# A change to a kernel

A Trainium2 kernel in raw Bass. Each change is traced through the code before it is run; then its result is given, and at the end why.

## The inputs

From the reference program:

~~~python
D_MODEL = 1024
BATCH = 1
SEQ = 512
DEPTH = 2
MLA_HEADS = 8
MLA_Q_LORA = 256
MLA_KV_LORA = 128
MLA_NOPE = 64
MLA_ROPE = 32
MLA_V = 64
MLA_WIDTH = MLA_HEADS * MLA_V
DIFF_HEADS = 4
DIFF_HEAD_DIM = 64
DIFF_WIDTH = DIFF_HEADS * 2 * DIFF_HEAD_DIM
DIFF_ROT = DIFF_HEAD_DIM // 4
ROPE_THETA = 500000.0
Q_BLOCK = 128
DEEPNORM_ALPHA = (2 * DEPTH) ** 0.25
DEEPNORM_BETA = (8 * DEPTH) ** -0.25
LN_EPS = 1e-5
RMS_EPS = 1e-6
IN_SPLITS = (MLA_Q_LORA, MLA_KV_LORA, MLA_ROPE, MLA_WIDTH,
             DIFF_WIDTH, DIFF_WIDTH, DIFF_WIDTH, DIFF_WIDTH, 2 * D_MODEL)
IN_COLS = sum(IN_SPLITS)
SSM_WIDTH = 512
SSM_GROUP = 16
SSM_GROUPS = SSM_WIDTH // SSM_GROUP
SSM_STATE = 64
LOG_DT_MIN = math.log(1e-3)
LOG_DT_MAX = math.log(1e-1)
ATTN_HEADS = 8
HEAD_DIM = 64
ATTN_WIDTH = ATTN_HEADS * HEAD_DIM
D_FF = 2816
FFN_RES = 0.5
N_SUB = 3
IN_WIDTH = SSM_WIDTH + 3 * ATTN_WIDTH + ATTN_HEADS + 2 * D_MODEL
_drawn_inputs = setup_inputs
def setup_inputs(seed=0):
    out = dict(first_inputs(seed))
    for name, value in second_inputs(seed + 1).items():
        if name != "x":
            out[name + "_2"] = value
    return out
def setup_inputs(seed=0):
    import zlib
    import numpy as np
    out = dict(_drawn_inputs(seed))
    spreads = {}
    factors = {'g_q': 8.0,
     'w_q_up': 3.417,
     'g_kv': 8.0,
     'w_kv_up': 3.075,
     'diff_lambda': 2.829,
     'g_diff': 8.0,
     'w_branch_a': 3.06,
     'b_merge': 8.0,
     'mod_b_2': 2.9,
     'norm_pre_2': 4.306,
     'norm_post_2': 5.621,
     'ssm_a_re_2': 200.0,
     'ssm_a_im_2': 65.64,
     'ssm_log_dt_2': 80.832,
     'ssm_b_re_2': 118.52,
     'ssm_b_im_2': 114.736,
     'ssm_c_re_2': 126.632,
     'ssm_c_im_2': 125.856}
    for name, (base, spread) in spreads.items():
        noise = np.random.default_rng([zlib.crc32(name.encode()), seed]).standard_normal(out[name].shape)
        drawn = base * np.exp(spread * noise) if base else spread * noise
        out[name] = __import__('jax').numpy.asarray(drawn.astype(out[name].dtype))
    for name, factor in factors.items():
        out[name] = (out[name] * factor).astype(out[name].dtype)
    return out
~~~

## The kernel

This version passes the check below. Parts that the changes do not touch are left out, as marked.

~~~python
import math
import numpy as np
import concourse.bass as bass
from concourse import mybir
from contextlib import ExitStack
F32 = mybir.dt.float32
F32R = mybir.dt.float32r
ALU = mybir.AluOpType
ACT = mybir.ActivationFunctionType
AX = mybir.AxisListType
P = 128
D = 1024
T = 512
DEPTH = 2
KT = D // P
TT = T // P
HA, QL, KVL, NOPE, ROPE, VH = 8, 256, 128, 64, 32, 64
# ... lines 18 to 26 left out
C_KR = QL + KVL
C_GA = C_KR + ROPE
C_QD = C_GA + AW
C_KD = C_QD + DW
C_VD = C_KD + DW
C_GB = C_VD + DW
C_G = C_GB + DW
RING = 4
BLK = 1024
SW, SG, SN, SP_ = 512, 16, 16, 64
NG = SW // SG
HF = 8
FF = 2816
FT = FF // P
# ... lines 41 to 43 left out
NSUB = 3
# ... lines 45 to 47 left out
class Count:
    def __init__(self, sem):
        self.sem, self.n = sem, 0
    def mark(self, ins):
        ins.then_inc(self.sem, 1)
        self.n = self.n + 1
    def done(self, eng, ins):
        self.mark(ins)
        eng.wait_ge(self.sem, self.n)
# ... lines 57 to 82 left out
        self.hi = [mem(f"w_hi{s}", [P, BLK], F32R) for s in range(RING)]
# ... lines 84 to 86 left out
        self.hi_done, self.lo_done, self.used = sem("w_hi_done"), sem("w_lo_done"), sem("w_used")
# ... lines 88 to 105 left out
    nc.tensor.matmul(out, wl, xh, start=start, stop=False)
    nc.tensor.matmul(out, wh, xl, start=False, stop=False)
    return nc.tensor.matmul(out, wh, xh, start=False, stop=stop)
# ... lines 109 to 111 left out
def values(nc, pe, ring, b0, xh, xl, out, after=None):
# ... lines 113 to 132 left out
        last = nc.tensor.matmul(out[:, t * P:(t + 1) * P], r[:, t:t + 1].broadcast_to([P, P]), ident, start=True, stop=True)
    return last
def first_block(nc, mem, consts, ring, bank, xT, xh, xl, l, w_in, g_q, w_q_up, g_kv, w_kv_up,
                diff_lambda, g_diff, w_branch_a, w_branch_b, b_merge, w_out, ln_gamma, ln_beta,
                lam_dram, c, mod_w, mod_cols):
    ident, rot_a, rot_d, rope_dram, ones, eps = consts
    ctx = ExitStack()
    sems = []
    def sem(name):
        sems.append(ctx.enter_context(nc.semaphore(name)))
        return sems[-1]
    V_GQ, V_GKV, V_GD, V_BM, V_LG, V_LB, V_C, NV = 0, 2, 3, 4, 20, 28, 36, 44
# ... lines 145 to 160 left out
    VA = mem("VA", [P, TT, AW], F32)
    VD = mem("VD", [P, TT, DW], F32)
    QD = mem("QD", [P, HD, T], F32)
    KD = mem("KD", [P, HD, T], F32)
    SG = mem("SG", [P, 2 * TT, T], F32)
# ... lines 166 to 168 left out
    sq = mem("sq", [P, 3, T], F32, over="PTr1")
# ... lines 170 to 194 left out
    acc = mem("acc", [P, T], F32, over="PTr0")
# ... lines 196 to 198 left out
    evac = [sem(f"evacuated{b}") for b in range(8)]
# ... lines 200 to 209 left out
    s_root, s_spread = sem("root_ready"), sem("root_spread")
    s_ctanh, s_mused, s_mturn = sem("c_tanh"), sem("mod_used"), sem("mod_turned")
    s_mload = [sem(f"mod_load{i}") for i in range(len(mraw))]
    s_dve, s_act = sem("dve_step"), sem("act_step")
    B_QD, B_KD, B_UP, B_VD, B_GA, B_GB, B_F = 4, 8, 12, 16, 20, 24, 28
    B_T = B_F + 3 * NG1
    B_BB = B_T + 3
# ... lines 217 to 247 left out
    FIRST_CH = 20
    slot_of = [i % 5 for i in range(FIRST_CH)] + [5 + i % 3 for i in range(24)] + [3 + i % 5 for i in range(28)]
    before = [max((d for d in range(i) if slot_of[d] == slot_of[i]), default=-1) for i in range(NCH)]
    load_at, at = [], 0
    for i in range(NCH):
        first = B_VD + 2 if before[i] < 0 and i < 3 else B_VD + 9 if before[i] < 0 and i < FIRST_CH else B_GB + 8
        if before[i] < 0 and i > FIRST_CH + 3:
            first = B_BB + 9
        at = max(at, first if before[i] < 0 else chunk_at[before[i]] + 9)
# ... lines 257 to 260 left out
    used, turn = [0] * 8, {}
    def hold(label, b):
        turn[label] = (b, used[b])
        used[b] += 1
# ... lines 265 to 270 left out
    for label, b in (("sum_lat", 4), ("rkr", 6), ("root_q", 5), ("root_kv", 7)):
# ... lines 272 to 315 left out
    for i, label in enumerate(order):
# ... lines 317 to 322 left out
    for i, label in enumerate(order):
# ... lines 324 to 326 left out
    for label, b in ((("mod", NGR - 5), 4), (("mod", NGR - 4), 5), (("out", 4), 6), (("mod", NGR - 3), 7), (("out", 5), 4),
                     (("mod", NGR - 2), 5), (("out", 6), 6), (("out", 7), 7), (("mod", NGR - 1), 4), ("mean", 5), ("var", 6)):
        hold(label, b)
    def free(pe, label):
        b, k = turn[label]
        if k:
            pe.wait_ge(evac[b], k)
        return bank[b]
    def held(label):
        return bank[turn[label][0]]
    def read(ins, label):
        return ins.then_inc(evac[turn[label][0]], 1)
    def wait_read(eng, label):
        b, k = turn[label]
        eng.wait_ge(evac[b], k + 1)
# ... lines 342 to 352 left out
    def _(sp):
        def source(n):
            if n < B_UP:
                first = ([0, P, 2 * P, C_KR - NOPE] + [C_QD + m * P for m in range(4)] + [C_KD + m * P for m in range(4)])[n]
# ... lines 357 to 364 left out
            ap, first = {"ga": (w, C_GA), "gb": (w, C_GB), "g1": (w, C_G), "g2": (w, C_G + D),
                         "ba": (wba, 0), "bb": (wbb, 0), "out": (wo, 0)}[kind]
            return ap[:, :, first + m * P:first + (m + 1) * P]
        def modulation(i):
            slot, first = slot_of[i], i // 4 * 512
# ... lines 370 to 406 left out
    def _(pe):
# ... lines 408 to 410 left out
        def product(out, n, s, kt, x, x_lo, wait=None, m=P):
            wh, wl = weights(n, s)
            for k in range(kt):
                if wait is not None:
                    pe.wait_ge(wait, k + 1)
                c = slice(k * P, k * P + m)
                last = mm3(nc, out, wh[:, c], wl[:, c], x[:, k, :], x_lo[:, k, :], k == 0, k == kt - 1)
            return last
# ... lines 419 to 437 left out
        def swap(i, src, rot, rows=slice(0, P)):
# ... lines 439 to 522 left out
        def attend_a(h, k):
# ... lines 524 to 528 left out
            ins = nc.tensor.matmul(out[r, :], VA[:, k, h * VH:(h + 1) * VH], PTr[h % 2][:, k, :],
# ... lines 530 to 550 left out
        def attend_d(h, k):
# ... lines 552 to 555 left out
            ins = nc.tensor.matmul(out[:, :], VD[:, k, h * P:(h + 1) * P], PTr[h % 2][:, k, :],
# ... lines 557 to 620 left out
        for i, label in enumerate(("mean", "var")):
# ... lines 622 to 631 left out
    def _(act):
        def hi(n):
            if n < B_END:
                split_hi(nc, act, ring, n, n // 4, n % 4, width(n))
        def copy(dst, label, src, scale=1.0):
# ... lines 637 to 653 left out
        for q, dst, b0, scale in (("qd", QD, B_QD, DH ** -0.5), ("kd", KD, B_KD, 1.0)):
# ... lines 655 to 703 left out
        def exp_d(j):
            for m in range(2):
                act.wait_ge(s_nm, NA + 2 * j + m + 1)
                act.wait_ge(s_tr, NA + max(j - 1, 0))
                read(nc.scalar.activation(PX[2 * (j % 2) + m][:, :], held(("sd", j, m))[:, :], ACT.Exp,
                                          bias=nmax[:, 1, 2 * j + m:2 * j + m + 1],
# ... lines 710 to 717 left out
        def gate(n):
# ... lines 719 to 722 left out
            if kind in ("g1", "g2"):
# ... lines 724 to 728 left out
                read(nc.scalar.activation((G2 if kind == "g2" else G1)[m][:, :], held((kind, m))[:, :], ACT.Tanh, scale=0.5,
                                          bias=half_b[:, i:i + 1]), (kind, m))
# ... lines 731 to 758 left out
    def _(dve):
        step = Count(s_dve)
        V = nc.vector
# ... lines 762 to 810 left out
        for i, label in enumerate(("root_q", "root_q", "root_kv")):
            wait_read(dve, ("lat", i))
            dve.wait_ge(s_spread, i // 2 + 1)
            ins = V.scalar_tensor_tensor(cT[:, i, :], cT[:, i, :], vcol[:, V_GQ + i:V_GQ + i + 1],
# ... lines 815 to 831 left out
        def chunk(i):
# ... lines 833 to 835 left out
            for k in range(2):
                w = mraw[slot][:, k * 512:(k + 1) * 512]
                cc = cs[:, 2 * (i % 4) + k:2 * (i % 4) + k + 1]
                if i % 4 == k == 0:
                    ins = V.tensor_scalar(macc[:, :], w, cc, None, ALU.mult)
                else:
                    ins = V.scalar_tensor_tensor(macc[:, :], w, cc, macc[:, :], ALU.mult, ALU.add)
# ... lines 843 to 904 left out
        def taken(n):
            kind, m = filler(n)
            if kind == "gb":
                gated(4 + m)
            if kind == "ba":
                dve.wait_ge(ring.used, n + 1)
                wait_read(dve, ("g1", m))
                label = (kind, m)
                read(V.scalar_tensor_tensor(G1[m][:, :], G1[m][:, :], 1.0, held(label)[:, :], ALU.add, ALU.mult), label)
                wait_read(dve, label)
            if kind == "bb":
                dve.wait_ge(ring.used, n + 1)
                wait_read(dve, ("g2", m))
                label = (kind, m)
                a, b = G1[m], G2[m]
                read(V.scalar_tensor_tensor(b[:, :], b[:, :], 1.0, held(label)[:, :], ALU.add, ALU.mult), label)
                wait_read(dve, label)
                step.done(dve, V.tensor_tensor(a[:, :], a[:, :], b[:, :], ALU.add))
                step.done(dve, V.tensor_scalar(MH[m][:, :], a[:, :], 0.5, None, ALU.mult))
                V.scalar_tensor_tensor(ML[m][:, :], a[:, :], 0.5, MH[m][:, :].bitcast(F32), ALU.mult, ALU.subtract).then_inc(s_m, 1)
                dve.wait_ge(s_m, m + 1)
# ... lines 926 to 988 left out
        at = {}
        def scaled(m):
            step.mark(V.tensor_tensor(xT[:, m, :], xT[:, m, :], lstd[:, :], ALU.mult))
            at[m] = step.n
# ... lines 993 to 1001 left out
    first, last = min(x.num for x in sems), max(x.num for x in sems)
# ... lines 1003 to 1015 left out
def second_block(nc, mem, consts, ring, bank, xT, xh, xl, l, mod_b, norm_pre,
                 norm_post, ffn_w_in, ffn_w_out, mix_w_in, forget_b, a_re, a_im, log_dt, b_re, b_im,
                 c_re, c_im, ssm_d, glu_w, attn_w_out, mix_w_out, mod_cols):
    ident, mask, ones, eps, u_dram, y_dram = consts
    ctx = ExitStack()
    sems = []
    def sem(name):
        sems.append(ctx.enter_context(nc.semaphore(name)))
# ... lines 1024 to 1029 left out
    modc = mem("modc", [P, NSUB, 3, KT], F32)
    pre_s = mem("pre_s", [P, NSUB, KT], F32)
    post_s = mem("post_s", [P, NSUB, KT], F32)
    prow = mem("prow", [P, P], F32)
    pcol = mem("pcol", [P, 3, GP], F32)
    ldt = mem("ldt", [P, 2], F32)
    Br, Bi = mem("Br", [P, GP, SG], F32), mem("Bi", [P, GP, SG], F32)
    fw = mem("fw", [P, KT, HF], F32)
# ... lines 1038 to 1044 stand in the diff
    ident_r, mask_r = mem("ident_r", [P, P], F32R, over="vrow2"), mem("mask_r", [P, P], F32R, over="prow")
    pick = mem("pick", [HF, HF], F32R)
    big = mem.at
# ... lines 1048 to 1053 stand in the diff
    Cr, Ci = mem("Cr", [P, GP, 9, SG], F32), mem("Ci", [P, GP, 9, SG], F32)
    Btr, Bti = mem("Btr", [P, GP, P], F32), mem("Bti", [P, GP, P], F32)
    Mt = mem("Mt", [P, NG, P], F32)
    T1r, T1i = mem("T1r", [P, GP, P], F32), mem("T1i", [P, GP, P], F32)
# ... lines 1058 to 1063 left out
    mem.at = big
# ... lines 1065 to 1082 left out
    VT = mem("VT", [P, TT, SW], F32, over="Cr")
    PTr = [mem(f"PT2{i}", [P, TT, T], F32, over="Btr", skip=i * 16 * T) for i in range(2)]
    OA = mem("OA", [P, 4, T], F32, over="Cr", skip=16 * T)
    oh, ol = mem("oh", [P, 4, T], F32R, over="Btr"), mem("ol", [P, 4, T], F32R, over="Bti")
    MH, ML = mem("MH2", [P, KT, T], F32R, over="QT2"), mem("ML2", [P, KT, T], F32R, over="Cr")
    fl = [mem(f"fl{i}", [HF, T], F32, over="acc2", skip=i * 4 * T) for i in range(2)]
    cum = fl[1]
    cum_h, cum_l = mem("cum_h", [HF, T], F32R, over="fl0"), mem("cum_l", [HF, T], F32R, over="fl1")
    nmax, rsum, rinv = (mem(x, [P, 32], F32, over="PWr", skip=128 * i) for i, x in enumerate(("nm2", "rs2", "ri2")))
# ... lines 1092 to 1103 stand in the diff
        turn[label] = (b, used[b])
        used[b] += 1
    def hold_loop(label, banks, times):
        turn[label] = {b: used[b] for b in banks}
        for b in banks:
# ... lines 1109 to 1118 stand in the diff
    for q in ("u", "k", "q"):
        for t in range(4):
            hold((q, t), t)
    hold("f", 4)
# ... lines 1123 to 1135 left out
        hold(("s", j), j % 3)
        hold(("t", j), 3 + j % 2)
        if j % TT == 0:
            hold(("o", j // TT), 5 + j // TT % 2)
# ... lines 1140 to 1150 stand in the diff
            pe.wait_ge(evac[b], k)
        return bank[b]
    def held(label):
        return bank[turn[label][0]]
    def read(ins, label):
        return ins.then_inc(evac[turn[label][0]], 1)
# ... lines 1157 to 1162 stand in the diff
    B_K, B_Q, B_V, B_MG = B_U + 4, B_U + 8, B_U + 12, B_U + 16
    B_MO = B_MG + 32
    B_END = B_OF[1] + 32
    assert B_MO + 8 == B_IN[1]
    CUT = [0, 6, 12, 17, 22]
# ... lines 1168 to 1179 left out
    def _(sp):
        sp.dma_start(prow[0:GP, :], a_re[bass.ds(l, 1)].rearrange("a (g h) p -> (a g) (h p)", h=2)).then_inc(s["params_in"], 16)
        sp.dma_start(prow[GP:2 * GP, :], a_im[bass.ds(l, 1)].rearrange("a (g h) p -> (a g) (h p)", h=2)).then_inc(s["params_in"], 16)
        sp.dma_start(ldt[2 * GP:3 * GP, :], log_dt[bass.ds(l, 1)].rearrange("a (g h) -> (a g) h", h=2)).then_inc(s["params_in"], 16)
        for dst, ap in ((Br, b_re), (Bi, b_im)):
            sp.dma_start(dst[:, :, :], ap[bass.ds(l, 1)].rearrange("a (g h) p n -> (h p) (a g) n", h=2)).then_inc(s["params_in"], 16)
# ... lines 1186 to 1189 left out
        def ffn(sub):
            def hidden(i):
# ... lines 1192 to 1203 left out
        for first in (M_U, M_K, M_Q):
# ... lines 1205 to 1237 left out
    def _(pe):
# ... lines 1239 to 1241 left out
        def product(out, n, b, kt, x, x_lo, wait=None, off=0, k0=0, total=None, at=0):
            wh, wl = weights(n, b)
            total = total or kt
            for k in range(kt):
                if wait is not None:
                    pe.wait_ge(wait, at + k0 + k + 1)
                cc = slice(off + k * P, off + k * P + P)
                last = mm3(nc, out, wh[:, cc], wl[:, cc], x[:, k0 + k, :], x_lo[:, k0 + k, :],
                           k0 + k == 0, k0 + k == total - 1)
            return last
        def products(labels, n0, x, x_lo, at, banks=None):
            banks = banks or [free(pe, label) for label in labels]
            for k in range(KT):
                pe.wait_ge(s["h_split"], at + k + 1)
                for b in range(4):
                    wh, wl = weights(n0 + b, b) if k == 0 else (ring.hi[b], ring.lo[b])
                    cc = slice(k * P, k * P + P)
# ... lines 1259 to 1278 stand in the diff
                    n = i * 4 + (B_IN[sub] + b)
                    product(bank[b], n, b, KT, xh, xl).then_inc(ring.used, 1)
            for b in range(4):
                if turn[f"in{sub}"][b]:
                    pe.wait_ge(evac[b], turn[f"in{sub}"][b])
# ... lines 1284 to 1299 stand in the diff
        products([("u", t) for t in range(4)], B_U, xh, xl, 8)
        pe.wait_ge(s["c_rows"], 64)
        for i, label in enumerate(("crow_r", "crow_i")):
            out = free(pe, label)
            for t in range(4):
                last = nc.tensor.transpose(out[:, t * P:(t + 1) * P], crow[:, i, t, :, :].rearrange("p d c -> p (d c)"), ident[:, :])
            last.then_inc(s["c_turned"], 1)
        for q, b0 in (("k", B_K), ("q", B_Q)):
            for t in range(4):
                product(free(pe, (q, t)), b0 + t, t, KT, xh, xl).then_inc(ring.used, 1)
# ... lines 1310 to 1314 left out
        for i in range(8):
            src = (T1r, T1i)[i // 4]
# ... lines 1317 to 1336 left out
        for part, label in ((Btr, "xr"), (Bti, "xi")):
# ... lines 1338 to 1370 left out
        def attend(h, k):
# ... lines 1372 to 1376 left out
            ins = nc.tensor.matmul(out[r, k * P:T], VT[:, k, h * 64:(h + 1) * 64], PTr[h % 2][:, k, k * P:T],
# ... lines 1378 to 1382 left out
        for j in range(NI):
            if j + 3 < NI:
                scores(j + 3)
            pe.wait_ge(s["probs"], j + 1)
# ... lines 1387 to 1389 left out
            last.then_inc(s["turned"], 1)
# ... lines 1391 to 1394 left out
        with nc.tensor.Fori(0, KT) as i:
            base = turn["merge"]
            for b, (x, x_lo, kt, ready) in enumerate(((xh, xl, KT, None), (xh, xl, KT, None), (zh, zl, 4, "z_split"), (oh, ol, 4, "o_split"))):
                n = i * 4 + (B_MG + b)
                out = b if b < 3 else 4
                pe.wait_ge(evac[out], i + base[out])
                if ready:
                    pe.wait_ge(s[ready], 4)
                last = product(bank[out], n, b, kt, x, x_lo)
                if b == 2:
                    pe.wait_ge(evac[3], i + base[3])
                    last = product(bank[3], n, b, kt, x, x_lo, off=512)
# ... lines 1407 to 1413 stand in the diff
        def hi(n, i=None, step=0):
            if n >= B_END:
                return
            b = n % 4
            if i is None:
                split_hi(nc, act, ring, n, loads(n, b), b, BLK)
# ... lines 1420 to 1441 stand in the diff
            e = 4 * sub
            b_in, b_of, tin, tout = B_IN[sub], B_OF[sub], turn[f"in{sub}"], turn[f"out{sub}"]
            def gates(i):
                for v in range(2):
                    act.wait_ge(ring.used, i * 4 + (b_in + 2 * v + 1))
                    if not isinstance(i, int):
                        act.wait_ge(s["hidden"], i * 2 + FT * sub)
                    nc.scalar.activation(th[v][:, :], bank[2 * v], ACT.Tanh, scale=0.5).then_inc(s["tanh"], 1)
                    for n in (b_in + 4 + 2 * v, b_in + 5 + 2 * v):
                        if isinstance(i, int):
                            hi(n)
                        else:
                            hi(n, i, 4)
# ... lines 1455 to 1473 stand in the diff
        S = small
        act.wait_ge(s["r_ready"], 1)
        nc.scalar.activation(S["tx"][:, :], S["r"][:, :], ACT.Tanh, scale=0.5).then_inc(s["tanh_r"], 1)
        act.wait_ge(s["x_ready"], 1)
        nc.scalar.activation(S["tx"][:, :], S["x"][:, :], ACT.Tanh, scale=0.5).then_inc(s["tanh_x"], 1)
        act.wait_ge(s["angle_ready"], 1)
        nc.scalar.activation(S["s1"][:, :], S["yr"][:, :], ACT.Sin).then_inc(s["sines"], 1)
        nc.scalar.activation(S["sh"][:, :], S["yr"][:, :], ACT.Sin, scale=0.5).then_inc(s["sines"], 1)
# ... lines 1482 to 1488 left out
        for q, dst, b0, scale in (("k", KTr, B_K, 1.0), ("q", QT, B_Q, 64 ** -0.5)):
# ... lines 1490 to 1555 left out
        for j in range(NI):
# ... lines 1557 to 1560 left out
            if q == 0 and h >= 2:
                act.wait_ge(s["attended"], h - 1)
            act.wait_ge(s["turned"], j + 1)
# ... lines 1564 to 1569 left out
        def merge(i):
            for v, b in enumerate((0, 1, 3)):
                act.wait_ge(ring.used, i * 4 + (B_MG + min(b, 2) + 1))
                if not (isinstance(i, int) and i == 0):
                    act.wait_ge(s["merged"], i)
                nc.scalar.activation(PX[v][:, :], bank[b], ACT.Tanh, scale=0.5).then_inc(evac[b], 1)
                for n in ((B_MG + 4 + v,) if v < 2 else (B_MG + 6, B_MG + 7)):
                    if isinstance(i, int):
                        hi(n + 4 * i)
                    else:
                        hi(n, i, 4)
        merge(0)
        with nc.scalar.Fori(1, KT - 1) as i:
            merge(i)
# ... lines 1584 to 1594 stand in the diff
        step = Count(s["dve_step"])
        V, S = nc.vector, small
        def tt(out, a, b, op):
            step.done(dve, V.tensor_tensor(out, a, b, op))
        def ts(out, a, x, op0, y=None, op1=None):
            ins = V.tensor_scalar(out, a, x, None, op0) if op1 is None else V.tensor_scalar(out, a, x, y, op0, op1)
            step.done(dve, ins)
        def stt(out, a, x, b, op0, op1):
            step.done(dve, V.scalar_tensor_tensor(out, a, x, b, op0, op1))
        MUL, ADD, SUB = ALU.mult, ALU.add, ALU.subtract
# ... lines 1605 to 1612 left out
        read(V.tensor_copy(vcol[:, 0:NV], held("vec")[:, 0:NV]), "vec")
        wait_read(dve, "vec")
        flat = modc[:, :, :, :].rearrange("p i j k -> p (i j k)")
        V.tensor_tensor(flat[:, None, :], mod_cols[:, bass.ds(l, 1), :], vcol[:, None, 0:MODC // P], ADD).then_inc(s["modulation"], 1)
# ... lines 1617 to 1669 stand in the diff
                step.n = i * 2 + base
                for v in range(2):
                    t = th[v]
                    dve.wait_ge(s["tanh"], i * 2 + (FT * sub + v + 1))
                    V.scalar_tensor_tensor(t[:, :], t[:, :], 1.0, bank[2 * v], ADD, MUL).then_inc(evac[2 * v], 1)
                    dve.wait_ge(evac[2 * v], i + (tin[2 * v] + 1))
                    dve.wait_ge(ring.used, i * 4 + (B_IN[sub] + 2 * v + 2))
                    V.tensor_tensor(t[:, :], t[:, :], bank[2 * v + 1], MUL).then_inc(evac[2 * v + 1], 1)
                    dve.wait_ge(evac[2 * v + 1], i + (tin[2 * v + 1] + 1))
                    to = bass.ds(i * 2 + v, 1)
                    ts(HH[:, to, :], t[:, None, :], 0.5, MUL)
                    V.scalar_tensor_tensor(HL[:, to, :], t[:, None, :], 0.5, HH[:, to, :].bitcast(F32), MUL, SUB).then_inc(s["hidden"], 1)
            with nc.vector.Fori(0, FT // 2) as i:
                hidden(i)
            step.n = base + FT
            if sub == 0:
                dve.wait_ge(s["params_in"], 16 * 8)
                V.tensor_copy(prow[2 * GP:3 * GP, :].rearrange("g (h p) -> g h p", h=2),
                              ldt[2 * GP:3 * GP, :, None].broadcast_to([GP, 2, SP_])).then_inc(s["dt_spread"], 1)
                split_dve(nc, dve, step, fwh[:, :, :], fwl[:, :, :], fw[:, :, :]).then_inc(s["f_split"], 1)
                tt(dmat[:, :, :], dmat[:, :, :], ident[0:SG, None, 0:SG].broadcast_to([SG, NG, SG]), MUL)
# ... lines 1691 to 1700 stand in the diff
        f = {x: t[:, :] for x, t in S.items()}
        are, aim, ld = (pcol[:, i, :] for i in range(3))
        ts(f["kf"], ld, 1 / LN2, MUL)
        ts(f["kf"], f["kf"], ROUND, ADD)
        ts(f["kf"], f["kf"], -ROUND, ADD)
        stt(f["r"], f["kf"], -LN2_HI, ld, MUL, ADD)
        V.scalar_tensor_tensor(f["r"], f["kf"], -LN2_LO, f["r"], MUL, ADD).then_inc(s["r_ready"], 1)
        ts(f["k"], f["kf"], -127.0, ALU.max, 128.0, ALU.min)
# ... lines 1709 to 1760 left out
        for i, label in enumerate(("crow_r", "crow_i")):
            dve.wait_ge(s["c_turned"], i + 1)
            for h in range(2):
                r = slice(h * SP_, (h + 1) * SP_)
                src = held(label)[r, :].rearrange("p (q h m) -> p q h m", h=2, m=SG)[:, :, h, :]
                ins = V.tensor_copy(ccol[r, i, :, :], src)
# ... lines 1767 to 1882 left out
            V.tensor_scalar(PX[j % 4][:, 0:n], PX[j % 4][:, 0:n], rinv[:, j:j + 1], None, MUL).then_inc(s["probs"], 1)
            gelu(j)
        dve.wait_ge(s["attended"], HF)
        for t in range(4):
            wait_read(dve, ("o", 2 * t))
            wait_read(dve, ("o", 2 * t + 1))
            split_dve(nc, dve, step, oh[:, t, :], ol[:, t, :], OA[:, t, :]).then_inc(s["o_split"], 1)
        dve.wait_ge(s["o_split"], 4)
        base, tb = step.n, turn["merge"]
        with nc.vector.Fori(0, KT) as i:
            step.n = i * 3 + base
            dve.wait_ge(evac[3], i + (tb[3] + 1))
            V.scalar_tensor_tensor(PX[2][:, :], PX[2][:, :], 1.0, bank[2], ADD, MUL).then_inc(evac[2], 1)
            dve.wait_ge(evac[2], i + (tb[2] + 1))
            dve.wait_ge(evac[0], i + (tb[0] + 1))
            stt(PX[2][:, :], PX[0][:, :], 1.0, PX[2][:, :], ADD, MUL)
            dve.wait_ge(evac[1], i + (tb[1] + 1))
            dve.wait_ge(ring.used, i * 4 + (B_MG + 4))
            V.scalar_tensor_tensor(PX[1][:, :], PX[1][:, :], 1.0, bank[4], ADD, MUL).then_inc(evac[4], 1)
            dve.wait_ge(evac[4], i + (tb[4] + 1))
            stt(PX[3][:, :], PX[2][:, :], 0.5, PX[1][:, :], MUL, ADD)
            to = bass.ds(i, 1)
            ts(MH[:, to, :], PX[3][:, None, :], 0.5, MUL)
            V.scalar_tensor_tensor(ML[:, to, :], PX[3][:, None, :], 0.5, MH[:, to, :].bitcast(F32), MUL, SUB).then_inc(s["merged"], 1)
# ... lines 1907 to 1914 stand in the diff
    assert last - first + 1 == len(sems)
    nc.sync.sem_clear(range(first, last + 1))
    nc.all_engine_barrier()
    ctx.close()
class Memory:
    def __init__(self, nc, base, end):
        self.nc, self.at, self.end, self.place = nc, base, end, {}
    def __call__(self, name, shape, dtype, over=None, skip=0):
# ... lines 1923 to 1926 left out
        if over is None:
            at = self.at
            self.at += size
            assert self.at <= self.end, (name, self.at - self.end)
        else:
            at = self.place[over] + skip
        self.place[name] = at
        return self.nc.alloc_sbuf_tensor_at(name, shape, dtype, offset=at)
def program(nc, out, arg):
    big_np, rope_np, lam_np = constants()
    rope_dram = nc.inline_tensor(rope_np, name="rotary")
    big = nc.inline_tensor(big_np, name="tables")
    lam_dram = nc.inline_tensor(lam_np, name="lambda_init")
    ctx = ExitStack()
    with ctx:
        base = (nc.sbuf_base + 31) // 32 * 32
        size = (nc.sbuf_usable_end - base) // 32 * 32 - 64
        ctx.enter_context(nc.sbuf_tensor("arena", [P, size // 4], F32))
        mem = Memory(nc, base, base + size)
        bank = [ctx.enter_context(nc.psum_tensor(f"bank{b}", [P, T], F32))[:, :] for b in range(8)]
        tables = mem("tables_sb", [P, big_np.shape[1]], F32)
        ident, rot_a, rot_d, mask = (tables[:, i * P:(i + 1) * P] for i in range(4))
        ones = mem("ones", [P, 4, P], F32)
        eps = mem("eps", [P, 4], F32)
        ring = Ring(mem, None)
        mod_cols = mem("mod_cols", [P, DEPTH, MODC // P], F32)
        xT = mem("xT", [P, KT, T], F32)
        xh = mem("xh", [P, KT, T], F32R)
        xl = mem("xl", [P, KT, T], F32R)
        u_dram, y_dram = (nc.dram_tensor(x, (SW, T), F32, kind="Internal").ap() for x in ("u_scratch", "y_scratch"))
        start = mem.at
        def turn(out_turned):
# ... lines 1959 to 1981 left out
            def _(pe):
                if not out_turned:
                    pe.wait_ge(s_in, 32)
                for i in range(8):
                    for j in range(4):
                        if out_turned:
                            t, k = i // 2, i % 2 * 4 + j
                            src = xT[:, k, t * P:(t + 1) * P]
                        else:
                            src = rows[:, j, i * P:(i + 1) * P]
# ... lines 1992 to 2005 left out
        mem.at = start
# ... lines 2007 to 2032 left out
~~~

## The check

Each version is built for the chip and then run in the instruction-level simulator with its race detector on. The run must end, and the outputs must be finite and agree with the reference within bounds. A version can fail by a data race, a semaphore race, a deadlock, NaN or inf, wrong values, a read of memory that it has not written, or a refusal by the build. The simulator fills memory that was never written with NaN and refuses most reads of bytes that still belong to an earlier tile.

## Change 1, to the kernel above

~~~diff
--- before.py
+++ after.py
@@ -1038,7 +1038,10 @@
     fwh, fwl = mem("fwh", [P, KT, HF], F32R), mem("fwl", [P, KT, HF], F32R)
     macc = [mem(f"th{i}", [P, T], F32) for i in range(2)]
     sqt = [mem(f"sqt{i}", [P, T], F32) for i in range(2)]
-    acc, rstd = mem("acc2", [P, T], F32), mem("rstd", [P, T], F32)
+    acc, roots = mem("acc2", [P, T], F32), mem("rstd", [P, 4, P], F32)
+    warm = mem("warm", [P, 1], F32)
+    post_r, pre_r = roots[:, 0, :], roots[:, 1, :]
+    ms, ms_t = (mem(x, [P, P], F32, over="tables_sb", skip=4 * P * (1 + i)) for i, x in enumerate(("ms", "ms_t")))
     th = macc
     PX = macc + sqt
     dmat = mem("dmat", [SG, NG, SG], F32)
@@ -1048,6 +1051,8 @@
     HH = mem("HH", [P, FT, T], F32R)
     HL = mem("HL", [P, FT, T], F32R)
     y = mem("y", [P, KT, T], F32, over="xh")
+    ysq = [mem(f"ysq{i}", [P, T], F32, over="xl", skip=4 * T * i) for i in range(2)]
+    ycr = [mem(f"ycr{i}", [P, T], F32, over="xl", skip=4 * T * (2 + i)) for i in range(2)]
     mem.at = big
     QT = mem("QT2", [P, HF // 2, T], F32)
     KTr = mem("KT2", [P, HF // 2, T], F32)
@@ -1092,12 +1097,14 @@
     ring.semaphores(sem)
     evac = [sem(f"evacuated{b}") for b in range(8)]
     names = ("vectors_in", "vectors_turned", "vectors_ready", "c_ready", "modulation", "h_split",
-             "square", "square_taken", "square_added", "mean_ready", "rstd_ready", "tanh", "hidden", "params_in", "dt_spread",
+             "square", "square_taken", "y_scaled", "y_square", "y_cross", "sums_taken", "mean_ready", "root_ready", "root_spread",
+             "tanh", "hidden", "params_in", "dt_spread",
              "tanh_r", "tanh_x", "sines", "r_ready", "x_ready", "angle_ready", "c_rows", "c_turned", "c_cols",
              "b_powers", "b_turned", "c_powers", "k_taps", "m_cleared", "m_in", "u_out", "u_in", "injected",
              "phases", "states", "chunk_out", "y_out", "y_in", "y_sum", "gelu_square", "gelu_arg", "gelu_tanh",
              "skip_added", "z_split", "f_split", "f_logits", "f_abs", "f_log", "cum_ready", "scores", "maxima",
-             "probs", "turned", "attended", "o_split", "merged", "dve_step")
+             "probs", "turned", "attended", "o_split", "merged", "dve_step", "tables", "pre_std", "post_ready",
+             "scaled", "new_mean", "h_high")
     s = {x: sem(x) for x in names}
     used, turn = [0] * 8, {}
     def hold(label, b):
@@ -1109,10 +1116,11 @@
             used[b] += times
     hold("vec", 5)
     hold("norm0", 7)
+    hold("pre0", 4)
     hold_loop("in0", range(4), FT // 2)
     hold_loop("out0", range(2), KT // 2)
-    hold("norm1", 7)
-    hold("norm2", 7)
+    for label, b in (("sq0", 7), ("ysq0", 6), ("ycr0", 5), ("post0", 4), ("pre1", 7)):
+        hold(label, b)
     hold("prow", 5)
     hold("crow_r", 5)
     hold("crow_i", 6)
@@ -1140,11 +1148,12 @@
     hold_loop("merge", range(5), KT)
     for m in range(KT):
         hold(("mo", m), m % 4)
-    hold("norm3", 7)
-    hold("norm4", 7)
+    for label, b in (("sq1", 7), ("ysq1", 6), ("ycr1", 5), ("post1", 4), ("pre2", 7)):
+        hold(label, b)
     hold_loop("in1", range(4), FT // 2)
     hold_loop("out1", range(2), KT // 2)
-    hold("norm5", 7)
+    hold("sq2", 7)
+    hold("post2", 4)
     def free(pe, label):
         b, k = turn[label]
         if k:
@@ -1157,6 +1166,11 @@
     def wait_read(eng, label):
         b, k = turn[label]
         eng.wait_ge(evac[b], k + 1)
+    def taken(i, m):
+        if i == 1:
+            b, k = turn[("mo", m)]
+            return evac[b], k + 1
+        return evac[m % 2], turn[f"out{i // 2}"][m % 2] + m // 2 + 1
     B_IN = (0, 44 + 32 + 16 + 32 + 8)
     B_OF = (B_IN[0] + 44, B_IN[1] + 44)
     B_U = B_OF[0] + 32
@@ -1259,20 +1273,43 @@
                     last = mm3(nc, banks[b], wh[:, cc], wl[:, cc], x[:, k, :], x_lo[:, k, :], k == 0, k == KT - 1)
                     if k == KT - 1:
                         last.then_inc(ring.used, 1)
-        def norm(e):
-            if e % 2 == 0:
-                out = free(pe, f"norm{e}")
-                for k in range(KT):
-                    pe.wait_ge(s["square"], 8 * e + k + 1)
-                    nc.tensor.matmul(out, ones[:, 2, :], sqt[k % 2][:, :], start=k == 0, stop=k == KT - 1).then_inc(
-                        s["mean_ready" if k == KT - 1 else "square_taken"], 1)
-                return
-            pe.wait_ge(s["square_added"], 8 * (e // 2) + 8)
-            nc.tensor.matmul(free(pe, f"norm{e}"), ones[:, 2, :], acc[:, :], start=True, stop=True).then_inc(s["mean_ready"], 1)
+        def sums(out, x, start, stop):
+            for g in range(TT):
+                r = slice(32 * g, 32 * g + 32)
+                last = nc.tensor.matmul(out[r, 0:P], ones[:, 2, 0:32], x[:, g * P:(g + 1) * P], start=start, stop=stop)
+            return last
+        def spread_root(n, label, r):
+            out = free(pe, label)
+            pe.wait_ge(s["root_ready"], n)
+            for g in range(TT):
+                one_row = ident[:, 32 * g:32 * g + 1].broadcast_to([P, P])
+                last = nc.tensor.matmul(out[:, g * P:(g + 1) * P], one_row, r, start=True, stop=True)
+            last.then_inc(s["root_spread"], 1)
+        def entry_norm():
+            out = free(pe, "norm0")
+            for k in range(KT):
+                pe.wait_ge(s["square"], k + 1)
+                sums(out, sqt[k % 2], k == 0, k == KT - 1).then_inc(s["mean_ready" if k == KT - 1 else "square_taken"], 1)
+            spread_root(1, "pre0", pre_r)
+        def out_sums(i, m):
+            for label, x in ([("ysq", ysq), ("ycr", ycr), ("sq", sqt)] if i < 2 else [("sq", sqt)]):
+                out = free(pe, f"{label}{i}") if m == 0 else held(f"{label}{i}")
+                if label == "sq":
+                    pe.wait_ge(*taken(i, m))
+                else:
+                    pe.wait_ge(s["y_square" if label == "ysq" else "y_cross"], 8 * i + m + 1)
+                last = sums(out, x[m % 2], m == 0, m == KT - 1)
+            last.then_inc(s["mean_ready" if m == KT - 1 else "sums_taken"], 1)
+        def exit_norm(i):
+            out_sums(i, KT - 1)
+            spread_root(2 * i + 2, f"post{i}", post_r)
+            if i < 2:
+                spread_root(2 * i + 3, f"pre{i + 1}", pre_r)
         pe.wait_ge(s["vectors_in"], 48)
         nc.tensor.transpose(held("vec")[:, 0:NV], vrow[0:NV, :], ident[0:NV, 0:NV]).then_inc(s["vectors_turned"], 1)
         def ffn(sub):
-            norm(3 * sub + sub)
+            if sub == 0:
+                entry_norm()
             def hidden(i):
                 for b in range(4):
                     pe.wait_ge(evac[b], i + turn[f"in{sub}"][b])
@@ -1284,16 +1321,17 @@
             products(None, B_IN[sub], xh, xl, 16 * sub, bank[0:4])
             with nc.tensor.Fori(1, FT // 2) as i:
                 hidden(i)
-            with nc.tensor.Fori(0, KT // 2) as i:
-                for v in range(2):
-                    pe.wait_ge(evac[v], i + turn[f"out{sub}"][v])
-                    for b in range(4):
-                        n = i * 8 + (B_OF[sub] + 4 * v + b)
+            for m in range(KT):
+                pe.wait_ge(evac[m % 2], m // 2 + turn[f"out{sub}"][m % 2])
+                for b in range(4):
+                    n = 4 * m + (B_OF[sub] + b)
+                    if m == 0:
                         pe.wait_ge(s["hidden"], FT * sub + CUT[b + 1])
-                        product(bank[v], n, b, CUT[b + 1] - CUT[b], HH, HL, k0=CUT[b], total=FT).then_inc(ring.used, 1)
-            norm(3 * sub + sub + 1)
+                    product(bank[m % 2], n, b, CUT[b + 1] - CUT[b], HH, HL, k0=CUT[b], total=FT).then_inc(ring.used, 1)
+                if m:
+                    out_sums(2 * sub, m - 1)
+            exit_norm(2 * sub)
         ffn(0)
-        norm(2)
         pe.wait_ge(s["dt_spread"], 1)
         out = free(pe, "prow")
         nc.tensor.transpose(out[:, 0:3 * GP], prow[0:3 * GP, :], ident[0:3 * GP, 0:3 * GP]).then_inc(s["vectors_turned"], 1)
@@ -1407,7 +1445,9 @@
                 last.then_inc(ring.used, 1)
         for m in range(KT):
             product(free(pe, ("mo", m)), B_MO + m, m % 4, KT, MH, ML, wait=s["merged"] if m == 0 else None).then_inc(ring.used, 1)
-        norm(3)
+            if m:
+                out_sums(1, m - 1)
+        exit_norm(1)
         ffn(1)
     @block.scalar
     def _(act):
@@ -1420,22 +1460,34 @@
             else:
                 per = step // 4
                 split_hi(nc, act, ring, i * step + n, i * per * (2 if b == 2 and B_MG <= n < B_MG + 32 else 1) + loads(n, b), b, BLK)
-        def square(e, k, src):
-            if k >= 2:
-                if e % 2:
-                    act.wait_ge(s["square_added"], 8 * (e // 2) + k - 1)
-                else:
-                    act.wait_ge(s["square_taken"], 7 * (e // 2) + k - 1)
-            nc.scalar.activation(sqt[k % 2][:, :], src, ACT.Square).then_inc(s["square"], 1)
-        def root(e):
-            act.wait_ge(s["mean_ready"], e + 1)
-            read(nc.scalar.activation(rstd[:, :], held(f"norm{e}"), ACT.Sqrt, bias=eps[:, 0:1]), f"norm{e}")
-        def norm_x(e):
+        def sqrt_table():
+            nc.scalar.activation(warm[:, :], eps[:, 0:1], ACT.Sqrt).then_inc(s["tables"], 1)
+        def take_y(i, m, src):
+            if m >= 2:
+                act.wait_ge(s["sums_taken"], 7 * i + m - 1)
+            elif m == 0 and i:
+                act.wait_ge(s["mean_ready"], i + 1)
+            nc.scalar.activation(y[:, m, :], src, ACT.Identity, scale=post_s[:, i, m:m + 1]).then_inc(s["y_scaled"], 1)
+            if i < 2:
+                nc.scalar.activation(ysq[m % 2][:, :], src, ACT.Square, scale=post_s[:, i, m:m + 1]).then_inc(s["y_square"], 1)
+            return nc.scalar.activation(sqt[m % 2][:, :], src, ACT.Square)
+        def root(r, label):
+            read(nc.scalar.activation(r, held(label)[:, 0:P], ACT.Sqrt, bias=eps[:, 0:1]), label)
+        def exit_norm(i):
+            act.wait_ge(s["mean_ready"], i + 2)
+            root(post_r, f"sq{i}")
+            if i < 2:
+                act.wait_ge(s["new_mean"], i + 1)
+                nc.scalar.activation(pre_r, ms[:, :], ACT.Sqrt, bias=eps[:, 0:1]).then_inc(s["pre_std"], 1)
+        def shift(i, k):
+            if k < KT - 1:
+                act.wait_ge(s["scaled"], 7 * i + k + 1)
+            else:
+                wait_read(act, f"pre{i}")
+            nc.scalar.activation(xh[:, k, :], th[k % 2][:, :], ACT.Identity, bias=modc[:, i, 0, k:k + 1]).then_inc(s["h_high"], 1)
+        def shifts(i):
             for k in range(KT):
-                if e:
-                    act.wait_ge(s["y_sum"], 8 * (e // 2 - 1) + k + 1)
-                square(e, k, xT[:, k, :])
-            root(e)
+                shift(i, k)
         for a, ap in ((V_MB, rows(mod_b)), (V_NP, rows(norm_pre)), (V_NQ, rows(norm_post))):
             act.dma_start(vrow[a:a + ap.shape[0], :], ap).then_inc(s["vectors_in"], 16)
         def ffn(sub):
@@ -1455,19 +1507,28 @@
             gates(0)
             with nc.scalar.Fori(1, FT // 2) as i:
                 gates(i)
+            act.wait_ge(s["post_ready"], 1)
             for m in range(KT):
                 n = b_of + 4 * m
-                for b in range(4):
+                for b in range(4 if m < KT - 1 else 3):
                     hi(n + 4 + b)
                 act.wait_ge(ring.used, n + 4)
-                square(e + 1, m, bank[m % 2])
-                nc.scalar.activation(y[:, m, :], bank[m % 2], ACT.Copy).then_inc(evac[m % 2], 1)
-            root(e + 1)
-        norm_x(0)
+                take_y(2 * sub, m, bank[m % 2]).then_inc(evac[m % 2], 1)
+                if m == KT - 2:
+                    sqrt_table()
+            exit_norm(2 * sub)
+            hi(b_of + 4 * KT + 3)
+        for k in range(KT):
+            if k >= 2:
+                act.wait_ge(s["square_taken"], k - 1)
+            nc.scalar.activation(sqt[k % 2][:, :], xT[:, k, :], ACT.Square).then_inc(s["square"], 1)
+        act.wait_ge(s["mean_ready"], 1)
+        root(pre_r, "norm0")
         for n in range(4):
             hi(B_IN[0] + n)
+        shifts(0)
         ffn(0)
-        norm_x(2)
+        shifts(1)
         for i, ap in enumerate((c_re, c_im)):
             for d in range(2):
                 act.dma_start(crow[:, i, :, d, :], ap[bass.ds(l, 1)].rearrange("a (t g) m p -> (g m) (a t) p", t=4)).then_inc(s["c_rows"], 16)
@@ -1584,11 +1645,14 @@
         merge(KT - 1)
         for m in range(KT):
             act.wait_ge(ring.used, B_MO + m + 1)
-            square(3, m, held(("mo", m)))
-            read(nc.scalar.activation(y[:, m, :], held(("mo", m)), ACT.Copy), ("mo", m))
-            hi(B_MO + 4 + m)
-        root(3)
-        norm_x(4)
+            read(take_y(1, m, held(("mo", m))), ("mo", m))
+            if m < KT - 1:
+                hi(B_MO + 4 + m)
+            if m == 0:
+                sqrt_table()
+        exit_norm(1)
+        hi(B_MO + 4 + KT - 1)
+        shifts(2)
         ffn(1)
     @block.vector
     def _(dve):
@@ -1617,53 +1681,92 @@
         dve.wait_ge(s["modulation"], 1)
         stt(pre_s[:, :, :], modc[:, :, 1, :], 1.0, vcol[:, V_NP:V_NP + 24].rearrange("p (i k) -> p i k", i=NSUB), ADD, MUL)
         tt(post_s[:, :, :], modc[:, :, 2, :], vcol[:, V_NQ:V_NQ + 24].rearrange("p (i k) -> p i k", i=NSUB), MUL)
-        for i in (0, 2):
-            ts(post_s[:, i, :], post_s[:, i, :], 0.5, MUL)
-        def add_square(e, k):
-            dve.wait_ge(s["square"], 8 * e + k + 1)
-            if k == 0:
-                V.tensor_copy(acc[:, :], sqt[0][:, :]).then_inc(s["square_added"], 1)
-            else:
-                V.tensor_tensor(acc[:, :], acc[:, :], sqt[k % 2][:, :], ADD).then_inc(s["square_added"], 1)
-            dve.wait_ge(s["square_added"], 8 * (e // 2) + k + 1)
-        def root(e):
-            wait_read(dve, f"norm{e}")
-            step.done(dve, V.reciprocal(rstd[:, :], rstd[:, :]))
-        def modulate(i):
-            root(2 * i)
+        ts(post_s[:, 0, :], post_s[:, 0, :], 0.5, MUL)
+        V.tensor_scalar(post_s[:, 2, :], post_s[:, 2, :], 0.5, None, MUL).then_inc(s["post_ready"], 1)
+        def cross(i, m):
+            dve.wait_ge(s["y_scaled"], 8 * i + m + 1)
+            if m >= 2:
+                dve.wait_ge(s["sums_taken"], 7 * i + m - 1)
+            V.tensor_tensor(ycr[m % 2][:, :], y[:, m, :], xT[:, m, :], MUL).then_inc(s["y_cross"], 1)
+        def entry_norm():
+            wait_read(dve, "norm0")
+            V.reciprocal(pre_r, pre_r).then_inc(s["root_ready"], 1)
+            step.done(dve, V.tensor_copy(ms[:, :], held("norm0")[:, 0:P]))
+            dve.wait_ge(s["root_spread"], 1)
             at = {}
             def scaled(k):
-                step.mark(V.scalar_tensor_tensor(th[k % 2][:, :], xT[:, k, :], pre_s[:, i, k:k + 1], rstd[:, :], MUL, MUL))
-                at[k] = step.n
-            scaled(0)
-            for k in range(KT):
-                t, shift = th[k % 2], modc[:, i, 0, k:k + 1]
-                dve.wait_ge(step.sem, at[k])
-                step.mark(V.tensor_scalar(xh[:, k, :], t[:, :], shift, None, ADD))
-                high = step.n
-                if k + 1 < KT:
-                    if k:
-                        dve.wait_ge(s["h_split"], 8 * i + k)
-                    scaled(k + 1)
-                dve.wait_ge(step.sem, high)
-                V.scalar_tensor_tensor(xl[:, k, :], t[:, :], shift, xh[:, k, :].bitcast(F32), ADD, SUB).then_inc(s["h_split"], 1)
-            dve.wait_ge(s["h_split"], 8 * i + KT)
-        def add_part(i):
-            root(2 * i + 1)
-            at = {}
-            def scaled(k):
-                step.mark(V.scalar_tensor_tensor(y[:, k, :], y[:, k, :], post_s[:, i, k:k + 1], rstd[:, :], MUL, MUL))
-                at[k] = step.n
+                ins = V.scalar_tensor_tensor(th[k % 2][:, :], xT[:, k, :], pre_s[:, 0, k:k + 1], held("pre0"), MUL, MUL)
+                ins.then_inc(s["scaled"] if k < KT - 1 else evac[turn["pre0"][0]], 1)
             scaled(0)
             for k in range(KT):
                 if k + 1 < KT:
+                    if k:
+                        dve.wait_ge(s["h_split"], k)
                     scaled(k + 1)
-                dve.wait_ge(step.sem, at[k])
+                low(0, k)
+            dve.wait_ge(s["h_split"], KT)
+        def low(i, k):
+            dve.wait_ge(s["h_high"], 8 * i + k + 1)
+            V.scalar_tensor_tensor(xl[:, k, :], th[k % 2][:, :], modc[:, i, 0, k:k + 1], xh[:, k, :].bitcast(F32), ADD, SUB).then_inc(s["h_split"], 1)
+        def exit_norm(i):
+            label, nxt = f"post{i}", f"pre{i + 1}"
+            wait_read(dve, f"sq{i}")
+            V.reciprocal(post_r, post_r).then_inc(s["root_ready"], 1)
+            if i < 2:
+                dve.wait_ge(s["root_ready"], 2 * i + 2)
+                a, b = f"ysq{i}", f"ycr{i}"
+                read(V.tensor_tensor(ms_t[:, :], held(a)[:, 0:P], post_r, MUL), a)
+                wait_read(dve, a)
+                read(V.scalar_tensor_tensor(ms_t[:, :], held(b)[:, 0:P], 2.0, ms_t[:, :], MUL, ADD), b)
+                wait_read(dve, b)
+                tt(ms_t[:, :], ms_t[:, :], post_r, MUL)
+                tt(ms[:, :], ms[:, :], ms_t[:, :], ADD)
+                V.tensor_scalar(ms[:, :], ms[:, :], 0.0, None, ALU.max).then_inc(s["new_mean"], 1)
+                dve.wait_ge(s["pre_std"], i + 1)
+                V.reciprocal(pre_r, pre_r).then_inc(s["root_ready"], 1)
+            dve.wait_ge(s["root_spread"], 2 * i + 2)
+            at = {}
+            def part(k):
+                ins = V.tensor_tensor(y[:, k, :], y[:, k, :], held(label), MUL)
+                if k == KT - 1:
+                    read(ins, label)
+                else:
+                    step.mark(ins)
+                    at[k] = step.n
+            def added(k):
+                if k == KT - 1:
+                    wait_read(dve, label)
+                else:
+                    dve.wait_ge(step.sem, at[k])
                 V.tensor_tensor(xT[:, k, :], xT[:, k, :], y[:, k, :], ADD).then_inc(s["y_sum"], 1)
-            dve.wait_ge(s["y_sum"], 8 * i + KT)
+            def scaled(k):
+                dve.wait_ge(s["y_sum"], 8 * i + k + 1)
+                if k >= 2:
+                    dve.wait_ge(s["h_split"], 8 * i + 8 + k - 1)
+                ins = V.scalar_tensor_tensor(th[k % 2][:, :], xT[:, k, :], pre_s[:, i + 1, k:k + 1], held(nxt), MUL, MUL)
+                ins.then_inc(s["scaled"] if k < KT - 1 else evac[turn[nxt][0]], 1)
+            part(0)
+            if i == 2:
+                for k in range(KT):
+                    if k + 1 < KT:
+                        part(k + 1)
+                    added(k)
+                dve.wait_ge(s["y_sum"], 8 * i + KT)
+                return
+            added(0)
+            dve.wait_ge(s["root_spread"], 2 * i + 3)
+            scaled(0)
+            for k in range(KT):
+                if k + 1 < KT:
+                    part(k + 1)
+                    added(k + 1)
+                    scaled(k + 1)
+                low(i + 1, k)
+            dve.wait_ge(s["h_split"], 8 * i + 16)
         def ffn(sub):
             part = 2 * sub
-            modulate(part)
+            if sub == 0:
+                entry_norm()
             tin = turn[f"in{sub}"]
             base = step.n
             def hidden(i):
@@ -1691,10 +1794,10 @@
                 ts(pick[:, :], ident[0:HF, 0:HF], -1.0, MUL)
                 step.done(dve, V.tensor_copy(ident_r[:, :], ident))
             for m in range(KT):
-                add_square(2 * part + 1, m)
-            add_part(part)
+                if sub == 0:
+                    cross(0, m)
+            exit_norm(part)
         ffn(0)
-        modulate(1)
         dve.wait_ge(s["vectors_turned"], 2)
         read(V.tensor_copy(pcol[:, :, :].rearrange("p i g -> p (i g)"), held("prow")[:, 0:3 * GP]), "prow")
         wait_read(dve, "prow")
@@ -1907,8 +2010,8 @@
             dve.wait_ge(s["merged"], i + 1)
         step.n = base + 3 * KT
         for m in range(KT):
-            add_square(3, m)
-        add_part(1)
+            cross(1, m)
+        exit_norm(1)
         ffn(1)
     work.close()
     first, last = min(x.num for x in sems), max(x.num for x in sems)
~~~

### Trace

1. The diff in order.
- Memory: `rstd` becomes `roots` [P,4,P] (2048 bytes, as before); `warm` [P,1] is new. `ms` and `ms_t` lie over `tables_sb` at byte 512 and 1024. `ysq` lies over `xl` slices 0 and 1, `ycr` over slices 2 and 3.
- Semaphores: twelve new, `square_added` and `rstd_ready` gone.
- Holds: `pre0` bank 4, `sq/ysq/ycr/post/pre` on 7/6/5/4/7, `sq2` 7, `post2` 4. `taken` names the evacuation of an output bank.
- Tensor queue: 32-row `sums`, `spread_root`, the output loop unrolled with `out_sums(m-1)` after product m.
- Scalar queue: `take_y`, `root`, `shift`, `sqrt_table`; one `hi` is moved after each exit norm.
- Vector queue: `cross`, `low`, a new `entry_norm` and `exit_norm`.

2. Tables. `ident, rot_a, rot_d, mask` occupy 512 bytes each, so `ms` covers `rot_a` and `ms_t` covers `rot_d`. The second block unpacks only `ident, mask, ...`. Would a later first block need `rot_a`? The loop in `program` is left out. `mod_cols` has a DEPTH axis that the first block fills and the second reads by `l`, and `x` passes from one whole input set to the other; this points to both first layers preceding both second layers. No printed line shows the contrary.

3. Other overlays. `fl1` is `acc2` plus 2048 bytes, which is exactly `roots`. Both roots are rewritten at exit 1, after attention, before use, so values lost during attention do not matter; `ms`, which must survive, is elsewhere. `warm` adds a few bytes; the total cannot be formed. `ms` is first written by `V.tensor_copy(ms[:, :], held("norm0")[:, 0:P])`, and `ms_t` by its first multiply.

4. `sums`: the stationary operand is `ones[:, 2, 0:32]`, K=128, M=32; the output starts at partition 0, 32, 64, 96. Four accumulation groups share a bank. Does the second `start` wipe the first group? The Trainium skill's PSUM page limits the clear to the bank and the quadrants written, and each group owns one quadrant. The three sums use three banks. Row 32g+j therefore holds token g*128+t in column t.

5. `spread_root`: a stationary operand that is one only at k = 32g gives `out[m, g*128+n] = r[32g, n]`, the right layout for T=512. Its start matmuls address disjoint columns, and none accumulates afterwards.

6. Root counts. `root_ready`: entry 1, exit 0 gives 2 and 3, exit 1 gives 4 and 5, exit 2 gives 6. The tensor queue waits 1, then `2*i+2`, `2*i+3`: equal. `root_spread` runs through the same numbers. `mean_ready` is 1, 2, 3, 4, and ACT's `exit_norm` waits `i+2`. The in-place `V.reciprocal(post_r, post_r)` is followed by `root_ready >= 2*i+2` before the vector engine reads it.

7. The output pipeline, trip by trip. m=0: ACT splits group 1, waits `ring.used` n+4, then writes `y`, `ysq[0]`, `sqt[0]`; the last read increments evac[0]. PE does product 1 in bank 1, then `out_sums(0,0)`, waiting y_square 1, y_cross 1, evac[0] = turn+1. m=2: ACT needs `sums_taken` >= 1, which is `out_sums(0,0)`, issued after product 1. Product 2 needs group 2, split at m=1 before `take_y(0,1)`. m=7: `take_y` needs sums_taken 6, from `out_sums(0,5)` after product 6. No cycle forms. `cross(0,m)` sits after DVE's parameter work, whose DMAs SP issues at its start, so PE's wait for it ends.

8. Delayed splits: `hi(b_of + 4*KT + 3)` is B_U+3 in sub 0, needed only by the next `products`; in sub 1 it is B_END+3, and `if n >= B_END: return` closes it. After mixing, B_MO+11 equals B_IN[1]+3, again needed later. PE's exit norm does not consume either.

9. Reuse of `sqt`, `ysq`, `ycr` between sublayers. Each sublayer makes 7 `sums_taken`, so `7*i+m-1` is exactly `out_sums(i,m-2)`. At i=1, m=0, `mean_ready >= 2` covers the last reads of sublayer 0. For the xl overlay, ACT's `ring.used` wait comes after all input or merge matmuls in PE order, and DVE reaches `ycr` through `y_scaled`. PE's reads of the overlays are covered before `low` rewrites xl: the exit waits for the root, which waits for `mean_ready`.

10. `sqt` also serves as PX[2:4] in the merge. ACT rewrites it only after `ring.used` B_MO+m+1; the first of those products waits `merged` up to 8, the last merge operation that reads PX[3]. That chain orders it.

11. `y` shares bytes with `xh`. Could `shift(i+1,k)` overwrite y[k] early? DVE's `scaled(k)` waits `y_sum >= 8*i+k+1`, after `added(k)`, and ACT waits `scaled` or, for k=7, `wait_read(act, f"pre{i}")`. Ordered. `th[k%2]` reuse at k=2 waits h_split 8i+9, which is `low(i+1,0)`; that waited for `h_high`, so ACT's read is over too. At k=7 the wait is 8i+14, equal to `low(i+1,5)`. In `entry_norm`, `scaled(2)` waits 1.

12. PE reads xh behind h_split only, though ACT now writes it. `low` waits `h_high` first, so h_split carries ACT's completion.

13. Banks. Bank 7: norm0, sq0, pre1; `free("sq0")` waits only for ACT's read, while DVE also copies norm0 into `ms`. Does PE overwrite early? The copy uses `step.done`, which precedes every h_split PE waited on in the input products. Bank 7 for pre1 waits sq0's root. ysq and ycr are read in 6 and 5, and PE next writes 4 and 7. The last pre and post reads do the increments.

14. `post_s` is ready before ACT through `post_ready`; `modc` reaches ACT through `scaled`. No vector operation takes two PSUM tensors. `tables` is never waited on, and `warm` is never read.

15. Values: new mean square = ms + r*(2*mean(xy) + r*mean(y²)); the code computes ysq*r, adds 2*ycr, multiplies by r, adds to ms, clamps at zero. `y` already carries `post_s`, and `Square` uses the same scale. Halving of post_s for i=0 and 2 remains. xT changes only in `added`, so ms stays true; fp32 rounding drift is small, and each layer starts anew.

16. Weighing. No printed line yields a race, cycle or wrong count. The riskiest new access is ACT's xh write over y, closed by `dve.wait_ge(s["y_sum"], 8 * i + k + 1)` before `scaled`. The unseen layer order over `rot_a` and the unseen space total leave some doubt. The forecast is that the version passes.

Verdict before the run: it passes the check (chance of passing: 83 in 100).

### Result

The version passed the check. It also gave the right result on a Trainium2 chip.

## Why change 1 passed

A near version failed with a data race:

~~~text
PsumBankConflict: PSUM bank conflict (core 0): Activation READ(bank0) and the earlier DVE READ(bank0) both use PSUM bank 0, partitions 0-31, and nothing orders them: the earlier instruction is DVE instruction #1305 and engine Activation is only synchronized with DVE instructions through #1298.
[cut]
~~~

From that version to this one (the hunks that bear on the fault; 4 others are left out):

~~~diff
--- before.py
+++ after.py
@@ -1454,6 +1461,4 @@
                 per = step // 4
                 split_hi(nc, act, ring, i * step + n, i * per * (2 if b == 2 and B_MG <= n < B_MG + 32 else 1) + loads(n, b), b, BLK)
-        def square(n, k, src):
-            nc.scalar.activation(sqt[k % 2][:, :], src, ACT.Square).then_inc(s["square"], 1)
         def sqrt_table():
             nc.scalar.activation(warm[:, :], eps[:, 0:1], ACT.Sqrt).then_inc(s["tables"], 1)
@@ -1463,9 +1468,8 @@
             elif m == 0 and i:
                 act.wait_ge(s["mean_ready"], i + 1)
-            square(8 * i + 8 + m, m, src)
+            nc.scalar.activation(y[:, m, :], src, ACT.Identity, scale=post_s[:, i, m:m + 1]).then_inc(s["y_scaled"], 1)
             if i < 2:
                 nc.scalar.activation(ysq[m % 2][:, :], src, ACT.Square, scale=post_s[:, i, m:m + 1]).then_inc(s["y_square"], 1)
-                act.wait_ge(s["y_cross"], 8 * i + m + 1)
-            return nc.scalar.activation(y[:, m, :], src, ACT.Identity, scale=post_s[:, i, m:m + 1])
+            return nc.scalar.activation(sqt[m % 2][:, :], src, ACT.Square)
         def root(r, label):
             read(nc.scalar.activation(r, held(label)[:, 0:P], ACT.Sqrt, bias=eps[:, 0:1]), label)
@@ -1680,8 +1684,9 @@
         ts(post_s[:, 0, :], post_s[:, 0, :], 0.5, MUL)
         V.tensor_scalar(post_s[:, 2, :], post_s[:, 2, :], 0.5, None, MUL).then_inc(s["post_ready"], 1)
-        def cross(i, m, src):
+        def cross(i, m):
+            dve.wait_ge(s["y_scaled"], 8 * i + m + 1)
             if m >= 2:
                 dve.wait_ge(s["sums_taken"], 7 * i + m - 1)
-            V.scalar_tensor_tensor(ycr[m % 2][:, :], src, post_s[:, i, m:m + 1], xT[:, m, :], MUL, MUL).then_inc(s["y_cross"], 1)
+            V.tensor_tensor(ycr[m % 2][:, :], y[:, m, :], xT[:, m, :], MUL).then_inc(s["y_cross"], 1)
         def entry_norm():
             wait_read(dve, "norm0")
@@ -1791,6 +1796,5 @@
             for m in range(KT):
                 if sub == 0:
-                    dve.wait_ge(ring.used, B_OF[0] + 4 * m + 4)
-                    cross(0, m, bank[m % 2])
+                    cross(0, m)
             exit_norm(part)
         ffn(0)
@@ -2007,6 +2011,5 @@
         step.n = base + 3 * KT
         for m in range(KT):
-            dve.wait_ge(ring.used, B_MO + m + 1)
-            cross(1, m, held(("mo", m)))
+            cross(1, m)
         exit_norm(1)
         ffn(1)
~~~

One place that is easy to break is the output bank during the exit sums. `take_y` reads it on the scalar engine, while the vector engine needs the same branch output for its cross product with `xT`.

The near version let both read PSUM: `cross(0, m, bank[m % 2])` began after `dve.wait_ge(ring.used, B_OF[0] + 4 * m + 4)` and, from `m` = 2, a wait on `sums_taken`; neither covers the scalar engine's reads of that output. The scalar engine, with no wait on that `cross` yet, ran `square(8 * i + 8 + m, m, src)` and the scaled Square on that bank. Its `act.wait_ge(s["y_cross"], 8 * i + m + 1)` stood after those two reads, so it guarded only the final Identity read.

The message reports an Activation READ and DVE instruction #1305, a READ, on bank 0, partitions 0-31. The pair is likely one of the two Squares and `cross`; the mixer's `held(("mo", m))` had the same form.

Here the scalar engine first writes `y[:, m, :]` and increments `y_scaled`. `dve.wait_ge(s["y_scaled"], 8 * i + m + 1)` precedes a multiply of `y` and `xT`, both in SBUF. Only the scalar engine now reads the output bank.

The rule comes from the message and the Trainium skill's PSUM page: two engines may not access one bank and quadrant together, two reads included.

The trace in hindsight. The forecast was right. Steps 6, 7, 9 and 11 decided it; their recounted semaphore values agree with the code. Step 7 listed `y`, `ysq[0]`, `sqt[0]` and the evacuation, but never asked whether a second engine reads the output bank, the risk the near version shows. Step 9's "DVE reaches `ycr` through `y_scaled`" names the closing wait without that reason.

Step 2's layer order and step 3's space total rested on left-out lines; the result shows that neither breaks this check. Step 7's claim that SP starts all the parameter transfers also rested partly on them.

To carry over. When a second engine is given a matmul output to use, check every read of that PSUM bank by both engines, reads against reads included; a wait before only the last of several reads leaves the earlier ones unordered.
